# Split of the KV-cache page loads between the SP and Pool DMA queues: page semaphores, page-number registers and load order in the sample stick-breaking phase

A Trainium2 kernel in raw Bass, reviewed for correctness before it was run.

## The reference

~~~python
import math
import jax, jax.numpy as jnp
from jax import lax
import numpy as np
D_MODEL = 1024
BATCH = 1
SEQ = 512
DEPTH = 2
DEC_BATCH = 8
DEC_SEQ = 8
PAST_LEN = 1024
PAGE_SIZE = 128
N_A = DEPTH // 2
N_B = DEPTH - N_A
DN_HEADS = 6
DN_DK = 128
DN_DV = 128
DN_CONV = 4
DN_CHUNK = 64
DN_QKV = DN_HEADS * (2 * DN_DK + DN_DV)
DN_WIDTH = DN_HEADS * DN_DV
SB_HEADS = 12
SB_DH = 64
SB_WIDTH = SB_HEADS * SB_DH
SB_BIAS_INIT = -9.0
Q_BLOCK = 128
N_MEM = 256
MEM_HEADS = 4
MEM_DH = 64
MEM_WIDTH = MEM_HEADS * MEM_DH
D_FF = 2816
FFN_CONV = 3
EPS = 1e-6
A_DN_COLS = DN_QKV + DN_WIDTH + 2 * DN_HEADS
A_IN_COLS = A_DN_COLS + MEM_WIDTH
A_MIX = DN_WIDTH + MEM_WIDTH
B_IN_COLS = SB_WIDTH + MEM_WIDTH
B_MIX = SB_WIDTH + MEM_WIDTH
kernel_name = "yoco_deltanet_stickbreaking_decoder_step"
def rms_norm(x, gain):
    xf = x.astype(jnp.float32)
    y = xf * lax.rsqrt(jnp.mean(xf * xf, axis=-1, keepdims=True) + EPS)
    return (y * gain.astype(jnp.float32)).astype(x.dtype)
def l2_normalize(x):
    xf = x.astype(jnp.float32)
    return xf * lax.rsqrt(jnp.sum(xf * xf, axis=-1, keepdims=True) + EPS)
def causal_conv(x, state, w, b=None):
    width, t = w.shape[0], x.shape[1]
    xp = jnp.concatenate([state.astype(x.dtype), x], axis=1)
    y = xp[:, 0:t] * w[0]
    for i in range(1, width):
        y = y + xp[:, i:i + t] * w[i]
    if b is not None:
        y = y + b
    return y, xp[:, xp.shape[1] - (width - 1):]
def gated_delta_rule(q, k, v, beta, g, s0):
    bsz, t, nh, dk = q.shape
    dv = v.shape[-1]
    c = min(DN_CHUNK, t)
    n = -(-t // c)
    pad = n * c - t
    def prep(a):
        a = jnp.pad(a, [(0, 0), (0, pad)] + [(0, 0)] * (a.ndim - 2))
        a = a.reshape((bsz, n, c) + a.shape[2:])
        return jnp.moveaxis(a, 3, 1)
    q, k, v, beta, g = (prep(a) for a in (q * dk ** -0.5, k, v, beta, g))
    gc = jnp.cumsum(g, axis=-1)
    idx = jnp.arange(c)
    tril = idx[:, None] >= idx[None, :]
    strict = idx[:, None] > idx[None, :]
    gamma = jnp.exp(jnp.where(tril, gc[..., :, None] - gc[..., None, :], -jnp.inf))
    kb = k * beta[..., None]
    low = jnp.where(strict, jnp.einsum('bhncd,bhnsd->bhncs', kb, k) * gamma, 0.0)
    rhs = jnp.concatenate([v * beta[..., None], kb * jnp.exp(gc)[..., None]], axis=-1)
    sol = lax.linalg.triangular_solve(jnp.eye(c, dtype=low.dtype) + low, rhs,
                                      left_side=True, lower=True)
    u, w = sol[..., :dv], sol[..., dv:]
    attn = jnp.einsum('bhncd,bhnsd->bhncs', q, k) * gamma
    q_dec = q * jnp.exp(gc)[..., None]
    g_last = gc[..., -1]
    k_dec = k * jnp.exp(g_last[..., None] - gc)[..., None]
    def step(s, xs):
        u_c, w_c, attn_c, qd_c, kd_c, gl_c = xs
        v_new = u_c - jnp.einsum('bhcd,bhde->bhce', w_c, s)
        o = jnp.einsum('bhcd,bhde->bhce', qd_c, s) + jnp.einsum('bhcs,bhse->bhce', attn_c, v_new)
        s = s * jnp.exp(gl_c)[..., None, None] + jnp.einsum('bhcd,bhce->bhde', kd_c, v_new)
        return s, o
    xs = tuple(jnp.moveaxis(a, 2, 0) for a in (u, w, attn, q_dec, k_dec, g_last))
    s_final, o = lax.scan(step, s0, xs)
    o = jnp.transpose(o, (1, 0, 3, 2, 4)).reshape(bsz, n * c, nh, dv)[:, :t]
    return o, s_final
def deltanet_mixer(proj, conv_state, s0, conv_w, a_log, dt_bias, o_gain):
    bsz, t = proj.shape[:2]
    qkv, conv_new = causal_conv(proj[..., :DN_QKV], conv_state, conv_w)
    qkv = jax.nn.silu(qkv)
    hk = DN_HEADS * DN_DK
    q = l2_normalize(qkv[..., :hk].reshape(bsz, t, DN_HEADS, DN_DK))
    k = l2_normalize(qkv[..., hk:2 * hk].reshape(bsz, t, DN_HEADS, DN_DK))
    v = qkv[..., 2 * hk:].reshape(bsz, t, DN_HEADS, DN_DV).astype(jnp.float32)
    z = proj[..., DN_QKV:DN_QKV + DN_WIDTH].reshape(bsz, t, DN_HEADS, DN_DV).astype(jnp.float32)
    b_in = proj[..., DN_QKV + DN_WIDTH:DN_QKV + DN_WIDTH + DN_HEADS].astype(jnp.float32)
    a_in = proj[..., DN_QKV + DN_WIDTH + DN_HEADS:A_DN_COLS].astype(jnp.float32)
    beta = jax.nn.sigmoid(b_in)
    g = -jnp.exp(a_log.astype(jnp.float32)) * jax.nn.softplus(a_in + dt_bias.astype(jnp.float32))
    o, s_new = gated_delta_rule(q, k, v, beta, g, s0.astype(jnp.float32))
    o = rms_norm(o, o_gain) * jax.nn.silu(z)
    return o.reshape(bsz, t, DN_WIDTH).astype(proj.dtype), conv_new, s_new.astype(s0.dtype)
def memory_kv(mem, mem_norm, w_mem_kv):
    mn = rms_norm(mem[None], mem_norm[:, None, None, :])
    kv = jnp.einsum('lbmd,lde->lbme', mn, w_mem_kv)
    shp = kv.shape[:3] + (MEM_HEADS, MEM_DH)
    return kv[..., :MEM_WIDTH].reshape(shp), kv[..., MEM_WIDTH:].reshape(shp)
def memory_attend(q, mk, mv):
    bsz, t = q.shape[:2]
    qh = q.reshape(bsz, t, MEM_HEADS, MEM_DH)
    s = jnp.einsum('bthd,bmhd->bhtm', qh, mk).astype(jnp.float32) * (MEM_DH ** -0.5)
    p = jax.nn.softmax(s, axis=-1).astype(mv.dtype)
    return jnp.einsum('bhtm,bmhd->bthd', p, mv).reshape(bsz, t, MEM_WIDTH)
def conv_ffn(x, state, w_up, conv_w, conv_b, w_down):
    h, state_new = causal_conv(x @ w_up, state, conv_w, conv_b)
    y = jax.nn.gelu(h[..., :D_FF], approximate=True) * h[..., D_FF:]
    return y @ w_down, state_new
def stick_breaking_block(q, k, v, bias, q_pos, k_pos):
    z = jnp.einsum('bqhd,bkhd->bhqk', q, k).astype(jnp.float32) * (SB_DH ** -0.5)
    z = z + bias.astype(jnp.float32)[None, :, None, None]
    mask = k_pos[None, :] < q_pos[:, None]
    log_keep = jnp.where(mask, jax.nn.log_sigmoid(-z), 0.0)
    incl = lax.cumsum(log_keep, axis=3, reverse=True)
    excl = jnp.concatenate([incl[..., 1:], jnp.zeros_like(incl[..., :1])], axis=-1)
    wts = jnp.where(mask, jnp.exp(jax.nn.log_sigmoid(z) + excl), 0.0)
    return jnp.einsum('bhqk,bkhd->bqhd', wts.astype(v.dtype), v)
def stick_breaking(q, k, v, bias, q_pos, k_pos):
    bsz, tq = q.shape[:2]
    qb = min(Q_BLOCK, tq)
    n = -(-tq // qb)
    pad = n * qb - tq
    qp = jnp.pad(q, ((0, 0), (0, pad), (0, 0), (0, 0))).reshape(bsz, n, qb, SB_HEADS, SB_DH)
    qp = jnp.transpose(qp, (1, 0, 2, 3, 4))
    pp = jnp.pad(q_pos, (0, pad)).reshape(n, qb)
    out = lax.map(lambda a: stick_breaking_block(a[0], k, v, bias, a[1], k_pos), (qp, pp))
    return jnp.transpose(out, (1, 0, 2, 3, 4)).reshape(bsz, n * qb, SB_HEADS, SB_DH)[:, :tq]
def run_trunk(x, q_pos, mem_k, mem_v, dn_conv0, dn_s0, ffn_conv0, k_past, v_past, k_pos_past,
              norm_mix_pre, norm_mix_post, norm_ffn_pre, norm_ffn_post,
              w_in_a, w_out_a, dn_conv_w, dn_a_log, dn_dt_bias, dn_o_gain,
              kv_norm, w_kv, w_in_b, w_out_b, sb_bias,
              ffn_w_up, ffn_conv_w, ffn_conv_b, ffn_w_down):
    bsz, t = x.shape[:2]
    h = x
    dn_s_new, dn_conv_new, ffn_conv_new = [], [], []
    k_new = v_new = k_all = v_all = k_pos = None
    for l in range(DEPTH):
        xn = rms_norm(h, norm_mix_pre[l])
        if l < N_A:
            proj = xn @ w_in_a[l]
            dn_out, c_new, s_new = deltanet_mixer(proj[..., :A_DN_COLS], dn_conv0[l], dn_s0[l],
                                                  dn_conv_w[l], dn_a_log[l], dn_dt_bias[l], dn_o_gain[l])
            dn_conv_new.append(c_new)
            dn_s_new.append(s_new)
            mem_out = memory_attend(proj[..., A_DN_COLS:], mem_k[l], mem_v[l])
            mix = jnp.concatenate([dn_out, mem_out], axis=-1) @ w_out_a[l]
        else:
            j = l - N_A
            proj = xn @ w_in_b[j]
            q = proj[..., :SB_WIDTH].reshape(bsz, t, SB_HEADS, SB_DH)
            sb_out = stick_breaking(q, k_all, v_all, sb_bias[j], q_pos, k_pos).reshape(bsz, t, SB_WIDTH)
            mem_out = memory_attend(proj[..., SB_WIDTH:], mem_k[l], mem_v[l])
            mix = jnp.concatenate([sb_out, mem_out], axis=-1) @ w_out_b[j]
        h = h + rms_norm(mix, norm_mix_post[l])
        f, fc_new = conv_ffn(rms_norm(h, norm_ffn_pre[l]), ffn_conv0[l], ffn_w_up[l],
                             ffn_conv_w[l], ffn_conv_b[l], ffn_w_down[l])
        ffn_conv_new.append(fc_new)
        h = h + rms_norm(f, norm_ffn_post[l])
        if l == N_A - 1:
            kv = rms_norm(h, kv_norm) @ w_kv
            k_new = kv[..., :SB_WIDTH].reshape(bsz, t, SB_HEADS, SB_DH)
            v_new = kv[..., SB_WIDTH:].reshape(bsz, t, SB_HEADS, SB_DH)
            k_all = jnp.concatenate([k_past.astype(k_new.dtype), k_new], axis=1)
            v_all = jnp.concatenate([v_past.astype(v_new.dtype), v_new], axis=1)
            k_pos = jnp.concatenate([k_pos_past, q_pos])
    return (h, jnp.stack(dn_s_new), jnp.stack(dn_conv_new), jnp.stack(ffn_conv_new), k_new, v_new)
def setup_inputs(seed: int = 0) -> dict:
    key = jax.random.key(seed)
    ks = iter(jax.random.split(key, 48))
    f32 = jnp.float32
    def nrm(shape, scale=1.0):
        return jax.random.normal(next(ks), shape, f32) * scale
    def gain(shape):
        return 1.0 + nrm(shape, 0.02)
    n_pages = PAST_LEN // PAGE_SIZE
    n_used = DEC_BATCH * n_pages
    n_phys = n_used + max(1, n_used // 4)
    page_table = jax.random.permutation(next(ks), n_phys)[:n_used].reshape(DEC_BATCH, n_pages).astype(jnp.int32)
    dt = jnp.exp(jax.random.uniform(next(ks), (N_A, DN_HEADS), f32,
                                    minval=math.log(1e-3), maxval=math.log(1e-1)))
    return {
        "x_prompt": nrm((BATCH, SEQ, D_MODEL)),
        "x_sample": nrm((DEC_BATCH, DEC_SEQ, D_MODEL)),
        "mem_prompt": nrm((BATCH, N_MEM, D_MODEL)),
        "cache_k": nrm((n_phys, PAGE_SIZE, SB_HEADS, SB_DH)),
        "cache_v": nrm((n_phys, PAGE_SIZE, SB_HEADS, SB_DH)),
        "page_table": page_table,
        "cache_mem_k": nrm((DEPTH, DEC_BATCH, N_MEM, MEM_HEADS, MEM_DH)),
        "cache_mem_v": nrm((DEPTH, DEC_BATCH, N_MEM, MEM_HEADS, MEM_DH)),
        "state_dn": nrm((N_A, DEC_BATCH, DN_HEADS, DN_DK, DN_DV), 0.1),
        "state_dn_conv": nrm((N_A, DEC_BATCH, DN_CONV - 1, DN_QKV)),
        "state_ffn_conv": nrm((DEPTH, DEC_BATCH, FFN_CONV - 1, 2 * D_FF)),
        "norm_mix_pre": gain((DEPTH, D_MODEL)),
        "norm_mix_post": gain((DEPTH, D_MODEL)),
        "norm_ffn_pre": gain((DEPTH, D_MODEL)),
        "norm_ffn_post": gain((DEPTH, D_MODEL)),
        "w_in_a": nrm((N_A, D_MODEL, A_IN_COLS), D_MODEL ** -0.5),
        "w_out_a": nrm((N_A, A_MIX, D_MODEL), A_MIX ** -0.5),
        "dn_conv_w": nrm((N_A, DN_CONV, DN_QKV), DN_CONV ** -0.5),
        "dn_a_log": jnp.log(jax.random.uniform(next(ks), (N_A, DN_HEADS), f32, minval=1.0, maxval=16.0)),
        "dn_dt_bias": dt + jnp.log(-jnp.expm1(-dt)),
        "dn_o_gain": gain((N_A, DN_DV)),
        "kv_norm": gain((D_MODEL,)),
        "w_kv": nrm((D_MODEL, 2 * SB_WIDTH), D_MODEL ** -0.5),
        "w_in_b": nrm((N_B, D_MODEL, B_IN_COLS), D_MODEL ** -0.5),
        "w_out_b": nrm((N_B, B_MIX, D_MODEL), B_MIX ** -0.5),
        "sb_bias": SB_BIAS_INIT + nrm((N_B, SB_HEADS), 0.5),
        "mem_norm": gain((DEPTH, D_MODEL)),
        "w_mem_kv": nrm((DEPTH, D_MODEL, 2 * MEM_WIDTH), D_MODEL ** -0.5),
        "ffn_w_up": nrm((DEPTH, D_MODEL, 2 * D_FF), D_MODEL ** -0.5),
        "ffn_conv_w": nrm((DEPTH, FFN_CONV, 2 * D_FF), FFN_CONV ** -0.5),
        "ffn_conv_b": nrm((DEPTH, 2 * D_FF), 0.01),
        "ffn_w_down": nrm((DEPTH, D_FF, D_MODEL), D_FF ** -0.5),
    }
def reference(x_prompt, x_sample, mem_prompt, cache_k, cache_v, page_table, cache_mem_k, cache_mem_v,
              state_dn, state_dn_conv, state_ffn_conv,
              norm_mix_pre, norm_mix_post, norm_ffn_pre, norm_ffn_post,
              w_in_a, w_out_a, dn_conv_w, dn_a_log, dn_dt_bias, dn_o_gain,
              kv_norm, w_kv, w_in_b, w_out_b, sb_bias, mem_norm, w_mem_kv,
              ffn_w_up, ffn_conv_w, ffn_conv_b, ffn_w_down):
    weights = (norm_mix_pre, norm_mix_post, norm_ffn_pre, norm_ffn_post,
               w_in_a, w_out_a, dn_conv_w, dn_a_log, dn_dt_bias, dn_o_gain,
               kv_norm, w_kv, w_in_b, w_out_b, sb_bias,
               ffn_w_up, ffn_conv_w, ffn_conv_b, ffn_w_down)
    bp, tp = x_prompt.shape[:2]
    dtp = x_prompt.dtype
    mem_k_p, mem_v_p = memory_kv(mem_prompt, mem_norm, w_mem_kv)
    y_prompt, dn_s_p, dn_c_p, ffn_c_p, k_p, v_p = run_trunk(
        x_prompt, jnp.arange(tp, dtype=jnp.int32), mem_k_p, mem_v_p,
        jnp.zeros((N_A, bp, DN_CONV - 1, DN_QKV), dtp),
        jnp.zeros((N_A, bp, DN_HEADS, DN_DK, DN_DV), dtp),
        jnp.zeros((DEPTH, bp, FFN_CONV - 1, 2 * D_FF), dtp),
        jnp.zeros((bp, 0, SB_HEADS, SB_DH), dtp), jnp.zeros((bp, 0, SB_HEADS, SB_DH), dtp),
        jnp.zeros((0,), jnp.int32), *weights)
    bs, ts = x_sample.shape[:2]
    past_len = page_table.shape[1] * cache_k.shape[1]
    k_past = cache_k[page_table].reshape(bs, past_len, SB_HEADS, SB_DH)
    v_past = cache_v[page_table].reshape(bs, past_len, SB_HEADS, SB_DH)
    y_sample, dn_s_s, dn_c_s, ffn_c_s, k_s, v_s = run_trunk(
        x_sample, past_len + jnp.arange(ts, dtype=jnp.int32), cache_mem_k, cache_mem_v,
        state_dn_conv, state_dn, state_ffn_conv,
        k_past, v_past, jnp.arange(past_len, dtype=jnp.int32), *weights)
    return (y_prompt, y_sample, dn_s_p, dn_c_p, ffn_c_p, k_p, v_p, mem_k_p, mem_v_p,
            dn_s_s, dn_c_s, ffn_c_s, k_s, v_s)
_drawn_inputs = setup_inputs
def setup_inputs(seed=0):
    import zlib
    import numpy as np
    out = dict(_drawn_inputs(seed))
    spreads = {}
    factors = {'norm_ffn_post': 3.559,
     'dn_o_gain': 3.332,
     'kv_norm': 2.726,
     'mem_norm': 2.902,
     'ffn_conv_b': 5.122}
    for name, (base, spread) in spreads.items():
        noise = np.random.default_rng([zlib.crc32(name.encode()), seed]).standard_normal(out[name].shape)
        drawn = base * np.exp(spread * noise) if base else spread * noise
        out[name] = __import__('jax').numpy.asarray(drawn.astype(out[name].dtype))
    for name, factor in factors.items():
        out[name] = (out[name] * factor).astype(out[name].dtype)
    return out
~~~

## The kernel before

This version passed the check below.

Parts that the change does not touch are left out, as marked.

~~~python
from contextlib import ExitStack
import numpy as np
import concourse.bass as bass
from concourse import mybir
from concourse.alu_op_type import AluOpType as ALU
ACT = mybir.ActivationFunctionType
F32 = mybir.dt.float32
F32R = mybir.dt.float32r
I32 = mybir.dt.int32
AX_X = mybir.AxisListType.X
P = 128
D_MODEL = 1024
KD = D_MODEL // P
SEQ = 512
DEC_B, DEC_T = 8, 8
NS = DEC_B * DEC_T
NT = SEQ + NS
HALF = NT // 2
DN_H = 6
QKV = 3 * DN_H
DN_TAPS, FF_TAPS = 4, 3
FF = 2816 // P
SB_H, DH = 12, 64
SBC = SB_H * DH // P
MEMC = 2
N_MEM = 256
PAGES = 8
NC = PAGES + 1
QC = 2 * DEC_T
ZW = PAGES * P + NS
SLOT = KD * P
THIRDS = [KD, KD, FF - 2 * KD]
NEG = -1.0e30
EPS = 1e-6
EXP_LN = "natural_log_exp_and_others"
SILU, GELU = "silu_and_others", "gelu_apprx_tanh_and_others"
NCH = SEQ // P
KVR = SBC * NT + NCH * SBC * P + SBC * P
ARENA = (QKV + DN_H + 2 * KD) * NT + KVR
CH = ARENA // NT
LEVELS = 7
LEVELS_S = 3
# ... lines 43 to 58 left out
SETS = 6
def block_of(k, g):
    pair, kind = k // 3 * 2, k % 3
    return (pair + kind // 2, g) if kind != 1 else (pair + g // 2, 4 + g % 2)
def constants():
# ... lines 64 to 73 left out
    new = neg((col // DEC_T == batch) & (col % DEC_T < row % DEC_T)).reshape(P, -1)
    pick = f(np.array([[[2 * block_of(k, r // 32)[1] + r % 16 // 8 == h for h in range(SB_H)] for k in range(2)]
                       for r in range(P)])).reshape(P, -1)
    sb = np.concatenate([f(s >= t), neg(s < t), np.zeros((P, SEQ - P), np.float32), new, pick], 1)
    return common, dn, sb
UNIT_PLAN = [("in_a", QKV + DN_H + MEMC), ("out_a", KD), ("up0", 2 * FF), ("down0", 3 * KD), ("k", SBC), ("v", SBC),
             ("in_b", SBC + MEMC), ("out_b", KD), ("up1", 2 * FF), ("down1", 3 * KD), ("mem0", 4), ("mem1", 4)]
UNITS = dict(UNIT_PLAN)
PLAIN = ("mem0", "mem1")
XSPLIT = [("in_a", KD), ("out_a", KD), ("up0", 2 * KD), ("down0", FF), ("k", 2 * KD), ("in_b", KD), ("out_b", KD), ("up1", 2 * KD),
# ... lines 84 to 99 left out
GAINS = ["mem0", "mem1", "mix_pre0", "mix_post0", "ffn_pre0", "ffn_post0", "kv", "mix_pre1", "mix_post1",
         "ffn_pre1", "ffn_post1"]
def build(nc, d):
    with ExitStack() as ctx:
        def sb(name, *shape, dt=F32):
            return ctx.enter_context(nc.sbuf_tensor(name, list(shape), dt))
        def sem(name):
            return ctx.enter_context(nc.semaphore(name))
        PB = ctx.enter_context(nc.psum_tensor("PB", [P, 8, 512], F32))
# ... lines 109 to 111 left out
        BIG, MIX, XN = (QKV + DN_H), (QKV + DN_H) + KD, (QKV + DN_H) + 2 * KD
# ... lines 113 to 148 left out
        CSB = P + SEQ + SETS * NS + 2 * SB_H
        sq = allv[:, BIG - 2:BIG, :]
        A, R = slice(0, KD), slice(MIX, XN)
        M, U, Z = slice(BIG, MIX), slice(KD, 2 * KD), slice(2 * KD, BIG)
        PLACE = {"in_a": (Z, R, M), "out_a": (M, R, M), "k": (U, R, M), "in_b": (A, Z, A), "out_b": (M, R, M)}
# ... lines 154 to 156 left out
        AHEAD = 6
# ... lines 158 to 162 left out
        PLACE = {n: (allv[:, x, :], parts[h.start, h.stop], parts[lo.start, lo.stop]) for n, (x, h, lo) in PLACE.items()}
# ... lines 164 to 199 left out
        kv_stored, mkv_stored, queries = sem("kv_stored"), sem("mkv_stored"), sem("queries")
        mem_k_in, mem_v_in = ([sem(f"mem_{x}_in{g}") for g in range(2)] for x in "kv")
        hid = sem("hid")
        ba_done, ba_out = sem("ba_done"), sem("ba_out")
# ... lines 204 to 217 left out
        NORMS = ["mix_pre0", "mem", "mix_post0", "ffn_pre0", "ffn_post0", "kv", "mix_post1", "ffn_pre1", "ffn_post1"]
        RSTDS = [1 if n in ("mix_pre0", "mem") else 2 for n in NORMS]
        stat = {n: sum(RSTDS[:i + 1]) for i, n in enumerate(NORMS)}
        SQUARES = [0 if "post" in n else KD * r for n, r in zip(NORMS, RSTDS)]
        POSTS = [n for n in NORMS if "post" in n]
        EARLY = [2 if n.startswith("mix") else 1 for n in POSTS]
        early = {n: sum(EARLY[:i]) for i, n in enumerate(POSTS)}
        PART = [slice(b * HALF, (b + 1) * HALF) for b in range(2)]
        squares = {n: sum(SQUARES[:i]) for i, n in enumerate(NORMS)}
        xflat = xnT[:, :, :].rearrange("p c n -> p (c n)")
        HW = DN_H * P
# ... lines 229 to 245 left out
        G = range(2)
# ... lines 247 to 292 left out
        MEM_SLOTS = [0, 1, 0, 1, 2, 3, 0, 1]
        MEM_TURN = [1, 1, 2, 2, 1, 1, 3, 3]
# ... lines 295 to 299 left out
        MEM_LOADS, LOADS = 16 * 5, 16 * 11
# ... lines 301 to 349 left out
        HID = {n: (i + 1) * 2 * KD for i, n in enumerate(["mix_post0", "ffn_post0", "mix_post1", "ffn_post1"])}
        def post_buffer(k):
            return sqsum if k == 0 else (sqone, sqtwo)[k % 2]
        ADDED, SQS = KD - 1, KD + 2
# ... lines 354 to 400 left out
        PRE = {"in_a": "mix_pre0", "up0": "ffn_pre0", "up1": "ffn_pre1", "k": "kv", "in_b": "mix_pre1"}
# ... lines 402 to 435 left out
        def act_turn(act, name, post, dst, then):
# ... lines 437 to 457 left out
            def late_scaled():
                act_post(act, post, 1)
                act_scaled(act, post, k, 1, dst, 1).then_inc(evacuated, n)
            if not then:
                late_squares()
                late_scaled()
# ... lines 464 to 479 left out
        def dve_turn(dve, name, post, src, then):
            wide, end = name.startswith("out"), UNIT0[name] + UNITS[name]
            s0 = HID[post] - 2 * KD
            for b in range(2):
                dve.wait_ge(rstd_ready, stat[post] - 1 + b)
                for k in range(KD + 2):
                    if k < KD:
                        if k == KD - 2 and wide:
                            dve.wait_ge(evacuated if b else half_out, end - 1 if b else early[post] + 1)
                        if k == KD - 1:
                            dve.wait_ge(evacuated if b else half_out, end if b else early[post] + (2 if wide else 1))
                        nc.vector.tensor_tensor(src[:, k, PART[b]], src[:, k, PART[b]], rstd[:, PART[b]], ALU.mult).then_inc(scaled, 1)
                    if 0 < k <= KD:
                        dve.wait_ge(scaled, s0 + KD * b + k)
                        nc.vector.tensor_tensor(hT[:, k - 1, PART[b]], hT[:, k - 1, PART[b]], src[:, k - 1, PART[b]],
                                                ALU.add).then_inc(hid, 1)
                    if then and k >= 2:
                        x_lo_half(dve, then, b, k - 2)
                    if b == 0 and k == 2:
                        if then:
                            dve_lo(dve, name, 0, 0, UNITS[name])
                        if wide:
                            dve_sum(dve, post, KD - 2, 1)
                    if b == 0 and k == 4 and then:
                        dve_lo(dve, name, 0, 1, UNITS[name])
        def act_hi(act, name, i, k, first=0):
            u = UNIT0[name] + first + k
            act.wait_ge(w_full[k], 16 * i + (u // 2 + 1) * 16)
            if not isinstance(i, int) or 2 * i + u > 1:
                act.wait_ge(unit_done, 2 * i + (u - 1))
            nc.scalar.activation(wparts[:, 0, k, :], ring[:, k, :], ACT.Copy).then_inc(hi_ready, 1)
# ... lines 511 to 532 left out
        def products(pe, name, dst, k, c, block, start, stop):
            _, h, lo = PLACE[name]
            pe.wait_ge(xlo, XLO0[name] + c + 1)
            for part, x in ((0, h), (0, lo), (1, h)):
                for b in range(2):
                    row_ = hi_at(name, c) if x is h else c
                    last = nc.tensor.matmul(dst(b), wparts[:, part, k, block * P:(block + 1) * P],
                                            x[:, row_, b * HALF:(b + 1) * HALF], start=start and part == 0 and x is h,
                                            stop=stop and part == 1)
            return last
        def products_half(pe, name, dst, k, c, block, b, start, stop):
            _, h, lo = PLACE[name]
            for part, x in ((0, h), (0, lo), (1, h)):
                row_ = hi_at(name, c) if x is h else c
                last = nc.tensor.matmul(dst, wparts[:, part, k, block * P:(block + 1) * P], x[:, row_, PART[b]],
                                        start=start and part == 0 and x is h, stop=stop and part == 1)
            return last
        def pe_out_end(pe, name, post):
            u0, s0 = UNIT0[name], SPLIT0[name]
            for b in range(2):
                for k in range(2):
# ... lines 554 to 556 left out
                    for c in range(KD):
                        last = products_half(pe, name, PB[:, 2 * b + k, 0:HALF], k, c, c, b, c == 0, c == KD - 1)
                        if b == 1 and k == 0 and c == 2:
                            pe_post(pe, post, 0)
                            last = None
# ... lines 562 to 577 left out
        def pe_turn(pe, name, post):
# ... lines 579 to 585 left out
            def chunk(b, k, c):
                if c == 0 and b == 0:
                    pe.wait_ge(lo_ready, s0 + k + 1)
                    if wide or k:
                        pe.wait_ge(half_out, early[post] + (k + 1 if wide else 1))
                    else:
                        pe.wait_ge(evacuated, u0 - 3)
                if c == 0 and b == 1:
                    pe.wait_ge(evacuated, u0 - (1 - k if wide else 3 * (1 - k)))
                pe.wait_ge(xlo, XLO0[name] + KD * b + c + 1)
                last = products_half(pe, name, PB[:, 2 * b + k, 0:HALF], k, c, c, b, c == 0, c == KD - 1)
                if b and c == KD - 1:
                    last.then_inc(unit_done, 1)
            for b, lag in enumerate((3, 4)):
                for c in range(KD + lag):
                    if c < KD:
                        stats(b, c)
                        chunk(b, 0, c)
                    if b == 0 and c == 2:
                        pe_post(pe, post, 1)
                    if c >= lag:
# ... lines 607 to 623 left out
        def pe_split(pe, name, pairs=None, end=None, between=None):
# ... lines 625 to 631 left out
            def turn_v(i, k, first=False):
                pe.wait_ge(evacuated, 2 * i + (u0 + k + 1))
                if not first:
                    pe.wait_ge(v_read, 2 * i + k)
                for t in range(NCH + 1):
# ... lines 637 to 677 left out
        def dve_normed(dve, name, u, dst, scale=None):
            k = u % 2
            dve.wait_ge(rstd_ready, stat["mix_pre0" if name == "in_a" else "kv"])
            dve.wait_ge(unit_done, UNIT0[name] + u + 1)
            for b in range(2):
# ... lines 683 to 689 left out
        def row(a, c, lo=0, hi=NT):
            if isinstance(c, int):
                return a[:, c, lo:hi]
            return a[:, bass.ds(c, 1), lo:hi].rearrange("p a n -> p (a n)")
# ... lines 694 to 718 left out
        def dve_down(dve, name, post, then):
            for w in range(3 * KD - 2):
                dve_lo(dve, name, 0, w % 2, w // 2 * 2 + 2)
                if w % 3 == 2 and w // 3:
                    dve_sum(dve, post, w // 3)
            dve_turn(dve, name, post, downv, then)
# ... lines 725 to 855 left out
        TILES = [(P, 0, NCH), (NS, NCH, NCH + 1)]
# ... lines 857 to 969 left out
        def tile_of(i, rows_, c, h0, h1):
            if isinstance(c, int):
                return tok[0:rows_, i, c, h0:h1]
            return tok[0:rows_, i, bass.ds(c, 1), h0:h1].rearrange("p a h -> p (a h)")
        def dn_pe(pe, s, c, before, levels, T, sample):
# ... lines 975 to 977 left out
            S_ = s["pe"].sem
# ... lines 979 to 992 left out
            for g in G:
                nc.tensor.matmul(bank(4 + g, T, T), ones[0:T, 0:T], heads(ib, g, T, T), start=True,
                                 stop=True).then_inc(S_, mark(f"bb{g}"))
            def kk(g):
                wait("dve", f"kn{g}")
# ... lines 998 to 1052 left out
            for g in G:
# ... lines 1054 to 1058 left out
                last.then_inc(S_, mark(f"wt{g}"))
            if not sample:
                for g in G:
                    wait("act", f"wt{g}")
# ... lines 1063 to 1090 left out
            for g in G:
                wait("act", f"wt{g}")
                for h in range(3 * g, 3 * g + 3):
                    dst = bank(4 + g)[:, h - 3 * g, :]
                    halves_ = dst.rearrange("p (x b t) -> p b x t", x=2, b=DEC_B)
                    for b in range(DEC_B):
                        nc.tensor.matmul(halves_[:, b, :, :], S8[h][:, b, :], qw[:, h, b, :, :], start=h == 3 * g and b == 0, stop=False)
                    last = nc.tensor.matmul(dst[:, T:], vb[0:T, h, :], TT[0:T, h, 0:T], start=False,
                                            stop=h == 3 * g + 2)
# ... lines 1100 to 1129 left out
        def dn_act(act, s, c, before, levels, T, sample, cols):
# ... lines 1131 to 1155 left out
            for l in range(1, levels):
                for g in G:
                    wait("pe", f"m{l}_{g}")
                    nc.scalar.activation(heads(M1, g, T, T), bank(g, T, T), ACT.Copy).then_inc(S_, mark(f"m{l}_{g}"))
            if not sample:
                for g in G:
                    wait("pe", f"wt{g}")
# ... lines 1163 to 1190 left out
        def dn_dve(dve, s, c, before, levels, T, sample, cols, out):
# ... lines 1192 to 1211 left out
            def lb(g):
                wait("pe", f"bb{g}")
                wait("dve", f"lt{g}")
                nc.vector.tensor_tensor(heads(LT, g, T, T), heads(LT, g, T, T), bank(4 + g, T, T), ALU.mult).then_inc(S_, mark(f"lb{g}"))
# ... lines 1216 to 1238 left out
            for l in range(1, levels):
# ... lines 1240 to 1250 left out
                if l <= 2:
                    kd(l - 1)
            if not sample:
                for h in range(DN_H):
                    g = h // 3
# ... lines 1256 to 1289 left out
        def dn_pool(pool, s, c, before, levels, T, sample, vcols):
# ... lines 1291 to 1320 left out
            nc.gpsimd.tensor_tensor(qdec[:, :, 0:T], qn[:, :, 0:T], eg[:, :, 0:T], ALU.mult).then_inc(S_, mark("qd"))
            if not sample:
                return
            pool.wait_ge(mem_w[1], 16 * MEM_TURN[7])
# ... lines 1325 to 1329 left out
        def dn_cols(c):
            def f(part, g):
                r = bigv[:, DN_H * part + 3 * g:DN_H * part + 3 * g + 3, :]
                return r[:, :, SEQ:NT] if isinstance(c, int) else r[:, :, bass.ds(c * P, P)]
            return f
        def dn_pairs(c):
            def f(g):
                r = bigv[:, 0:2 * DN_H, SEQ:NT] if isinstance(c, int) else bigv[:, 0:2 * DN_H, bass.ds(c * P, P)]
                return r.rearrange("p (a h) n -> p a h n", a=2)[:, :, 3 * g:3 * g + 3, :]
            return f
# ... lines 1340 to 1527 left out
            pool.wait_ge(m_asked, layer + 1)
        PAIRS = SB_H // 2
        hd = steps("hd", dict(pe="c00 c01 c02 c10 c11 c12 z0 z1 z2 z3 z4 z5 v", act="w0 w1 a0 l0 a1 l1 o",
                              dve="d00 d01 d02 d10 d11 d12 e0 e1 e2 e3 e4 e5 m0 m1 x0 x1"))
        st = steps("st", dict(pe="r t0 t1 t2 zn a0 a1", act="xw t0 t2 m y0 y1 yn xe xl o0 o1", dve="d t1 k n s c"))
        zoff = [0, 512, 896, 1152]
        zP = [xs_[:, 0:1280], xs_[:, 1280:2560], xs_[:, 2560:3840],
              mkv[:, :, :, :, :].rearrange("p l w c n -> p (l w c n)")[:, 0:1280]]
        sP = [stats[:, 0:1280], stats[:, 1280:2560]]
        col_in_bank = [0, 0, 0, 384]
        GROUPS = [(0,), (1, 3), (2,)]
        FILLS = [f"c{e}{i}" for e in range(2) for i in range(3)] + [f"z{i}" for i in range(6)] + ["v"]
        PAST = PAGES * P
        zS, sS = membuf[:, 0:ZW], membuf[:, ZW:2 * ZW]
        wT = membuf[:, 2 * ZW:2 * ZW + NC * P].rearrange("p (c r) -> p c r", c=NC)
        oS = membuf[:, 3328:3328 + 2 * P]
        qz = big[:, 12288:12288 + DEC_B * SBC * 32].rearrange("p (b f x) -> p b f x", b=DEC_B, f=SBC)
        SLOTS, GRAN = 6, 2048
        page_in = {kind: [sem(f"{kind}page_in{i}") for i in range(SLOTS)] for kind in "kv"}
        page_used = sem("page_used")
        q_ready, bias_ready = sem("q_ready"), sem("bias_ready")
        grans = [("k", 0, x % 2, x // 2) for x in range(4)]
        for k in range(SETS):
            if k + 1 < SETS:
                grans += [("k", k + 1, x % 2, x // 2) for x in range(4)]
            grans += [("v", k, x // 2, x % 2) for x in range(4)]
        gran_no = {g: n for n, g in enumerate(grans)}
        gran_pages = [8 if g[1] % 3 == 1 else 4 for g in grans]
        def slot(n):
            return big[:, n % SLOTS * GRAN:(n % SLOTS + 1) * GRAN]
        def landed(n):
            return 16 * sum(gran_pages[m] for m in range(n % SLOTS, n + 1, SLOTS) if grans[m][0] == grans[n][0])
        def gran_cols(n, g):
            k = grans[n][1]
            if k % 3 == 1:
                return slot(n).rearrange("p (r c n) -> p r c n", r=2, c=4)[:, g // 2, :, g % 2 * P:(g % 2 + 1) * P]
            return slot(n).rearrange("p (c n) -> p c n", c=4)[:, :, g * P:(g + 1) * P]
        def fill_no(p, name):
            at = FILLS.index(name)
            if p == PAIRS - 1 and name == "v":
                at -= 6
            return 6 + 13 * p + at if p >= 0 else at - 6
        def filling(n):
            if n < 6:
                return -1, FILLS[6 + n]
            p, at = divmod(n - 6, 13)
            return p, "v" if p == PAIRS - 1 and at == 6 else FILLS[at]
        def bank_of(p, name):
            return fill_no(p, name) % 4
        def wait_bank(pe, p, name):
# ... lines 1578 to 1603 left out
        def pe_head_c(pe, p, e):
            s = hd["pe"]
            pe.wait_ge(hd["dve"].sem, hd["dve"].at(f"x{e}", p - 1))
            for i, js in enumerate(GROUPS):
                wait_bank(pe, p, f"c{e}{i}")
                for j in js:
                    r, behind = region(bank_of(p, f"c{e}{i}"), j), range(j + 1, NCH)
                    last = nc.tensor.matmul(r, suffix, zreg(sP[e], j), start=True, stop=not behind)
                    for jj in behind:
                        last = nc.tensor.matmul(r[:, (jj - j) * P:], ones, zreg(sP[e], jj), start=False, stop=jj == NCH - 1)
# ... lines 1614 to 1616 left out
            pe.wait_ge(hd["act"].sem, hd["act"].at("w1", p))
            wait_bank(pe, p, "v")
            for j in range(NCH):
                for e, half in enumerate(halves_of):
                    last = nc.tensor.matmul(PB[half, bank_of(p, "v"), j * P:SEQ], vtok[:, j, p * P + half.start:p * P + half.stop],
                                            zreg(zbuf(p, e), j), start=j == 0, stop=j == NCH - 1)
            last.then_inc(s.sem, s.mark("v"))
        def pe_set_z(pe, k):
            S = st["pe"]
            if k == 0:
                pe.wait_ge(q_ready, 1)
            for span in range(2):
                if k and span == 0:
                    pe.wait_ge(st["act"].sem, st["act"].at("t0", k - 1))
                if k and span == 1:
                    pe.wait_ge(st["dve"].sem, st["dve"].at("t1", k - 1))
                for bb in range(2):
                    n = gran_no["k", k, bb, span]
                    pe.wait_ge(page_in["k"][n % SLOTS], landed(n))
                    for g in range(4):
                        pair, f = block_of(k, g)
                        last = nc.tensor.matmul(PB[32 * g:32 * g + 32, 4 + span, :].rearrange("p (c n) -> p c n", c=4),
                                                qz[:, 2 * pair + bb, f, :], gran_cols(n, g), start=bb == 0, stop=bb == 1)
                    last.then_inc(page_used, 1)
            if k:
                pe.wait_ge(st["act"].sem, st["act"].at("t2", k - 1))
            for g in range(4):
                pair, f = block_of(k, g)
                last = nc.tensor.matmul(PB[32 * g:32 * g + 32, 7, 0:NS],
                                        qblk[:, f, 2 * pair:2 * pair + 2, :].rearrange("p b x -> p (b x)"),
                                        kvT[:, f, SEQ:NT], start=True, stop=True)
            last.then_inc(S.sem, S.mark("zn"))
        def pe_set_r(pe, k):
            S = st["pe"]
            pe.wait_ge(st["act"].sem, st["act"].at("o1", k))
            for bb in range(2):
                last = nc.tensor.transpose(PB[:, 6, (2 + bb) * P:(3 + bb) * P], oS[:, bb * P:(bb + 1) * P], ident)
            last.then_inc(S.sem, S.mark("r"))
        def pe_set_t(pe, k):
            S = st["pe"]
            pe.wait_ge(st["act"].sem, st["act"].at("xw", k))
            for u in range(2):
                for c in range(4):
                    last = nc.tensor.transpose(PB[:, 4 + u, c * P:(c + 1) * P], zS[:, (4 * u + c) * P:(4 * u + c + 1) * P],
                                               ident)
                last.then_inc(S.sem, S.mark(f"t{u}"))
            nc.tensor.transpose(PB[0:NS, 7, 0:P], zS[:, PAST:ZW], ident).then_inc(S.sem, S.mark("t2"))
        def pe_set_a(pe, k, bb):
            S = st["pe"]
            if bb == 0:
                pe.wait_ge(st["dve"].sem, st["dve"].at("t1", k))
                pe.wait_ge(st["act"].sem, st["act"].at("m", k))
            else:
                pe.wait_ge(st["act"].sem, st["act"].at("yn", k))
            for span in range(2):
                n = gran_no["v", k, bb, span]
                pe.wait_ge(page_in["v"][n % SLOTS], landed(n))
                for c in range(4):
                    for g in range(4):
                        last = nc.tensor.matmul(PB[32 * g:32 * g + 32, 6 + bb, 0:P], wT[:, 4 * span + c, 32 * g:32 * g + 32],
                                                gran_cols(n, g)[:, c, :], start=span == 0 and c == 0, stop=False)
                last.then_inc(page_used, 1)
            for g in range(4):
                f = block_of(k, g)[1]
                last = nc.tensor.matmul(PB[32 * g:32 * g + 32, 6 + bb, 0:P], wT[0:NS, PAGES, 32 * g:32 * g + 32],
                                        vnew64[0:NS, f * P:(f + 1) * P], start=False, stop=True)
            last.then_inc(S.sem, S.mark(f"a{bb}"))
        def pe_sb(pe):
            hd["pe"].skip(pe, -1, "c00", "c01", "c02", "c10", "c11", "c12")
            st["pe"].skip(pe, -1, "r", "t0", "t1", "t2")
            pe_set_z(pe, 0)
            pe_pair_z(pe, 0)
            hd["pe"].skip(pe, -1, "v")
            st["pe"].skip(pe, -1, "a0", "a1")
            for p in range(PAIRS):
# ... lines 1692 to 1722 left out
        def act_set_t(act, k):
            S = st["act"]
# ... lines 1725 to 1729 left out
        def act_set_m(act, k):
            S = st["act"]
            act.wait_ge(st["pe"].sem, st["pe"].at("r", k + 1))
            pair, f0 = block_of(k, 0)
            for e in range(2):
                half = slice(64 * e, 64 * e + 64)
                for bb in range(2):
                    x = 16 * bb + 8 * e
                    src = PB[half, 6, (2 + bb) * P:(3 + bb) * P]
                    if k % 3 == 1:
                        dst = mixT[half, f0:f0 + 2, SEQ:NT].rearrange("p f (r b t) -> p r b f t", b=2, t=DEC_T)[
                            :, pair:pair + 2, bb, :, :]
                        src = src.rearrange("p (r f x) -> p r f x", r=2, x=32)[:, :, :, x:x + DEC_T]
                    else:
                        dst = mixT[half, 0:4, SEQ + (2 * pair + bb) * DEC_T:SEQ + (2 * pair + bb + 1) * DEC_T]
                        src = src.rearrange("p (f x) -> p f x", x=32)[:, :, x:x + DEC_T]
                    last = nc.scalar.activation(dst, src, ACT.Copy)
            last.then_inc(S.sem, S.mark("m"))
        def act_set_y(act, k):
            S = st["act"]
            bias = sbias[:, k % 3 % 2:k % 3 % 2 + 1]
            for span in range(2):
                act.wait_ge(page_used, gran_no["k", k, 1, span] + 1)
                nc.scalar.activation(zS[:, 512 * span:512 * span + 512], PB[:, 4 + span, :], ACT.Identity,
                                     bias=bias).then_inc(S.sem, S.mark(f"y{span}"))
            act.wait_ge(st["pe"].sem, st["pe"].at("zn", k - 1))
            nc.scalar.activation(zS[:, PAST:ZW], PB[:, 7, 0:NS], ACT.Identity, bias=bias).then_inc(S.sem, S.mark("yn"))
        def act_set_s(act, k):
            S = st["act"]
# ... lines 1759 to 1762 left out
        def act_set_w(act, k):
            S = st["act"]
            act.wait_ge(st["dve"].sem, st["dve"].at("d", k))
            nc.scalar.activation(zS, zS, ACT.Exp).then_inc(S.sem, S.mark("xw"))
        def act_set_o(act, k, bb):
            S = st["act"]
            act.wait_ge(st["pe"].sem, st["pe"].at(f"a{bb}", k))
            nc.scalar.activation(oS[:, bb * P:(bb + 1) * P], PB[:, 6 + bb, 0:P], ACT.Copy).then_inc(S.sem, S.mark(f"o{bb}"))
        def act_sb(act):
            hd["act"].skip(act, -1, "w0", "w1")
# ... lines 1773 to 1837 left out
        def dve_set_t(dve, k):
            S = st["dve"]
            dve.wait_ge(st["pe"].sem, st["pe"].at("t1", k))
            nc.vector.tensor_copy(wT[:, 4:8, :], PB[:, 5, :].rearrange("p (c r) -> p c r", c=4)).then_inc(S.sem, S.mark("t1"))
        def dve_set_k(dve, k):
            S = st["dve"]
# ... lines 1844 to 1848 left out
        def dve_set_s(dve, k):
            S = st["dve"]
            dve.wait_ge(st["act"].sem, st["act"].at("xl", k - 1))
            nc.vector.tensor_tensor(sS, sS, zS, ALU.max).then_inc(S.sem, S.mark("s"))
        def dve_set_c(dve, k):
            S = st["dve"]
# ... lines 1855 to 1857 left out
        def dve_set_d(dve, k):
            S = st["dve"]
# ... lines 1860 to 1892 left out
        def page_loader(eng):
            page_at = {}
            def page_number(at):
                return eng.value_load(pages[0:1, at:at + 1])
            def keep_pages(*pairs):
                for at in [a for a in page_at if a // (2 * PAGES) not in pairs]:
                    del page_at[at]
                for pair in pairs:
                    for at in range(2 * pair * PAGES, 2 * (pair + 1) * PAGES):
                        if at not in page_at:
                            page_at[at] = page_number(at)
            def page_loads(n):
                kind, k, bb, span = grans[n]
                cache = d[f"{kind}pages"]
                pair, f0 = block_of(k, 0)
                wide = 256 if k % 3 == 1 else 512
                to = slot(n).rearrange("p (c n) -> p c n", n=wide)
                if n >= SLOTS:
                    eng.wait_ge(page_used, n - SLOTS + 1)
                for x in range(gran_pages[n]):
                    at = (2 * (pair + x // 4) + bb) * PAGES + 4 * span + x % 4
                    eng.dma_start(to[:, x, :], cache[bass.ds(page_at[at], 1), :, f0 * P:f0 * P + wide].rearrange(
                        "a p n -> p (a n)")).then_inc(page_in[kind][n % SLOTS], 16)
            return keep_pages, page_loads
        def pool_values(pool):
            keep_pages, page_loads = page_loader(pool)
            for n, (kind, k, bb, span) in enumerate(grans):
                if kind == "v":
                    if (bb, span) == (0, 0) and k in (0, 2, 3):
                        keep_pages(*{0: (0, 1), 2: (1, 2), 3: (2, 3)}[k])
                    page_loads(n)
        def pool_queries(pool):
            nc.gpsimd.memset(qz[:, :, :, :], 0.0).then_inc(po.sem, po.inc())
            pool.wait_ge(po.sem, po.value)
            by_pair = qz[:, :, :, :].rearrange("p (r b) f x -> p r b f x", b=2)
            for e in range(2):
                half = slice(64 * e, 64 * e + 64)
                for bb in range(2):
                    src = mixT[half, 0:SBC, SEQ:NT].rearrange("p f (r b t) -> p r b f t", b=2, t=DEC_T)
                    last = nc.gpsimd.tensor_copy(by_pair[half, :, bb, :, 16 * bb + 8 * e:16 * bb + 8 * e + 8],
                                                 src[:, :, bb, :, :])
            last.then_inc(q_ready, 1)
        def mem_place(layer, which):
            if which == 0:
                return lambda i, k: [(mkv[:, layer, 0, k, :], PB[:, k, 0:N_MEM])]
            return lambda i, k: [(mkv[:, layer, 1, :, k * P:(k + 1) * P], PB[:, k, 0:N_MEM].rearrange("p (t n) -> p t n", t=2))]
        def dve_v(dve, u):
            col = slice(u * P, (u + 1) * P)
# ... lines 1941 to 2056 left out
        def _(dve):
# ... lines 2058 to 2079 left out
            dve.wait_ge(gated, 2 + QKV)
            dn_run(dve, "dve", dn_dve, lambda c: (dn_cols(c), (lambda g: mixT[:, 3 * g:3 * g + 3, SEQ:NT]) if isinstance(c, int)
                                                 else (lambda g: mixT[:, 3 * g:3 * g + 3, bass.ds(c * P, P)])),
                   lambda i, value: dve_mem_kv(dve, i, value))
# ... lines 2084 to 2103 left out
        def _(pool):
# ... lines 2105 to 2122 left out
                pool.wait_ge(po.sem, po.value)
                nc.gpsimd.tensor_copy(mask4[32 * x:32 * x + 32, :],
                                      same8[32 * x:32 * x + 32, 32 * x:32 * x + 32:DEC_T]).then_inc(po.sem, po.inc())
            pool.wait_ge(po.sem, po.value)
            pool.wait_ge(tk_dve, 5)
            pool.wait_ge(unit_done, UNIT0["out_a"])
            dn_run(pool, "pool", dn_pool, lambda c: ((bigv[:, 2 * DN_H:3 * DN_H, SEQ:NT] if isinstance(c, int)
                                                      else bigv[:, 2 * DN_H:3 * DN_H, bass.ds(c * P, P)]),),
                   lambda i, value: pool_mem_kv(pool, i, value))
            pool.wait_ge(dn_s["dve"].sem, dn_s["dve"].at("oz1"))
            pool_mem(pool, 0)
            for layer in range(2):
                if layer:
                    pool.dma_start(pconst[:, 0:CSB], d["c_sb"]).then_inc(consts_b, 16)
                    pool.wait_ge(evacuated, UNIT0["in_b"] + UNITS["in_b"])
                    pool.wait_ge(v_read, SBC)
                    pool_mem(pool, 1)
                    pool_queries(pool)
                    pool_values(pool)
                pool.wait_ge(hid, HID[f"mix_post{layer}"])
                if layer:
                    pool.wait_ge(kv_stored, 16 * 3)
                nc.gpsimd.memset(rawp[:, :, 0:FF_TAPS - 1], 0.0).then_inc(pads_zeroed, 1)
                pool.wait_ge(state_in, 16 * (layer + 1))
                pool.wait_ge(dnconv_out if layer == 0 else ffconv_out, 16)
                pool_conv(pool, f"up{layer}", FF_TAPS, 2 * FF)
                pool.wait_ge(tail_kept, 2 + QKV + 2 * FF * (layer + 1))
                pool.dma_start(d["o_ffconv"][layer], cnew[:, :]).then_inc(ffconv_out, 16)
                if not layer:
                    pool.wait_ge(pads_ready, QKV + 2 * FF)
                    pool.dma_start(cstate[:, :], d["ff_state"][1]).then_inc(state_in, 16)
            pool.wait_ge(ffconv_out, 32)
        @block.sync
        def _(sp):
            def load(s, dst, src):
                sp.dma_start(dst, src).then_inc(s, 16)
            def unit_of(name, u, k):
# ... lines 2160 to 2183 left out
            def feed(name, first=0, count=None):
                n = UNITS[name] if count is None else count
                def pair(i, first):
                    u0, s0 = UNIT0[name] + first, SPLIT0[name] + first
                    for k in range(2):
                        sp.wait_ge(lo_ready, 2 * i + (s0 + k - 1))
                        r = 2 * i + (u0 + k)
                        src = d["w8"][r] if isinstance(r, int) else d["w8"][bass.ds(r, 1), :, :].rearrange("a p n -> p (a n)")
                        sp.dma_start(ring[:, k, :], src).then_inc(w_full[k], 16)
                if first == 0:
# ... lines 2194 to 2234 left out
            feed("out_a", first=2, count=KD - 2)
            feed("up0")
            feed("down0")
            feed("k")
            feed("v")
            feed("in_b")
            sp.wait_ge(evacuated, UNIT0["in_b"])
            sp.wait_ge(v_read, SBC)
            sp.dma_start(d["o_k"], kvT[:, :, :]).then_inc(kv_stored, 16)
            sp.dma_start(d["o_v"], vtok[:, :, :]).then_inc(kv_stored, 16)
            sp.dma_start(d["o_vs"], vnew64[0:NS, :]).then_inc(kv_stored, 16)
            sp.wait_ge(unit_done, UNIT0["out_b"])
            for g in range(2):
                mem_k_load(1, g)
            for g in range(2):
                mem_v_load(1, g)
            feed("out_b", count=2)
            keep_pages, page_loads = page_loader(sp)
            keep_pages(0, 1)
            for n in range(3):
                page_loads(n)
            sp.wait_ge(m_mixed, nth(1, NCH))
            for n in range(3, len(grans)):
                kind, k, bb, span = grans[n]
                if kind == "k":
                    if (bb, span) == (0, 0) and k in (3, 4):
                        keep_pages(*{3: (1, 2), 4: (2, 3)}[k])
                    page_loads(n)
            feed("out_b", first=2, count=KD - 2)
            feed("up1")
            feed("down1")
            for b in range(2):
                for k in range(0, KD, 2):
                    sp.wait_ge(hid, HID["ffn_post1"] - 2 * KD + KD * b + k + 2)
                    store(sp, d["o_y"][k:k + 2, :, PART[b]].rearrange("c p n -> p c n"), hT[:, k:k + 2, PART[b]])
            sp.wait_ge(kv_stored, 16 * 3)
            sp.wait_ge(stored, n_stored[0])
def kernel(**inputs):
    from concourse.bacc import Bacc
    from concourse.bass_utils import run_bass_kernel_spmd
    x = {n: np.asarray(a) for n, a in inputs.items()}
    A = np.ascontiguousarray
    nu = D_MODEL // P
    def units(w):
        return w.reshape(nu, P, -1, P).transpose(2, 1, 0, 3).reshape(-1, P, nu * P)
# ... lines 2280 to 2303 left out
    arrays = {
        "xT": A(np.concatenate([x["x_prompt"].reshape(SEQ, -1), x["x_sample"].reshape(NS, -1)]).T.reshape(nu, P, NT)),
        "memT": A(x["mem_prompt"][0].T.reshape(nu, P, N_MEM)),
        "w8": np.concatenate([units(parts[n]) if n in parts else down_units(x["ffn_w_down"][int(n[-1])])
                              for n, _ in UNIT_PLAN]),
        "w_ba": A(wa[:, zcols:zcols + 2 * DN_H].reshape(nu, P, 2 * DN_H).transpose(1, 0, 2)),
# ... lines 2310 to 2329 left out
    d = {n: nc.dram_tensor(f"in_{n}", a.shape, mybir.dt.from_np(a.dtype), kind="ExternalInput").ap() for n, a in arrays.items()}
    d.update({n: nc.dram_tensor(n, s, F32, kind="ExternalOutput").ap() for n, s in outs.items()})
# ... lines 2332 to 2352 left out
~~~

## The change

The paged K and V cache is streamed through six shared slots of `big`, filled by two DMA queues. Previously SP loaded all K granules and Pool all V granules. Now SP loads the wide ones (four pages of 512 columns) and Pool the narrow ones (`k % 3 == 1`, eight pages of 256 columns), so the granules with many small transfers sit on one queue. The arrival semaphores become one set per queue, and each queue keeps only the page numbers its own sets need.

~~~diff
--- before.py
+++ after.py
@@ -1542,9 +1542,9 @@
         wT = membuf[:, 2 * ZW:2 * ZW + NC * P].rearrange("p (c r) -> p c r", c=NC)
         oS = membuf[:, 3328:3328 + 2 * P]
         qz = big[:, 12288:12288 + DEC_B * SBC * 32].rearrange("p (b f x) -> p b f x", b=DEC_B, f=SBC)
         SLOTS, GRAN = 6, 2048
-        page_in = {kind: [sem(f"{kind}page_in{i}") for i in range(SLOTS)] for kind in "kv"}
+        page_in = [[sem(f"{q}page_in{i}") for i in range(SLOTS)] for q in ("sp_", "pool_")]
         page_used = sem("page_used")
         q_ready, bias_ready = sem("q_ready"), sem("bias_ready")
         grans = [("k", 0, x % 2, x // 2) for x in range(4)]
         for k in range(SETS):
@@ -1552,12 +1552,14 @@
                 grans += [("k", k + 1, x % 2, x // 2) for x in range(4)]
             grans += [("v", k, x // 2, x % 2) for x in range(4)]
         gran_no = {g: n for n, g in enumerate(grans)}
         gran_pages = [8 if g[1] % 3 == 1 else 4 for g in grans]
+        def narrow(n):
+            return int(grans[n][1] % 3 == 1)
         def slot(n):
             return big[:, n % SLOTS * GRAN:(n % SLOTS + 1) * GRAN]
         def landed(n):
-            return 16 * sum(gran_pages[m] for m in range(n % SLOTS, n + 1, SLOTS) if grans[m][0] == grans[n][0])
+            return 16 * sum(gran_pages[m] for m in range(n % SLOTS, n + 1, SLOTS) if narrow(m) == narrow(n))
         def gran_cols(n, g):
             k = grans[n][1]
             if k % 3 == 1:
                 return slot(n).rearrange("p (r c n) -> p r c n", r=2, c=4)[:, g // 2, :, g % 2 * P:(g % 2 + 1) * P]
@@ -1631,9 +1633,9 @@
                 if k and span == 1:
                     pe.wait_ge(st["dve"].sem, st["dve"].at("t1", k - 1))
                 for bb in range(2):
                     n = gran_no["k", k, bb, span]
-                    pe.wait_ge(page_in["k"][n % SLOTS], landed(n))
+                    pe.wait_ge(page_in[narrow(n)][n % SLOTS], landed(n))
                     for g in range(4):
                         pair, f = block_of(k, g)
                         last = nc.tensor.matmul(PB[32 * g:32 * g + 32, 4 + span, :].rearrange("p (c n) -> p c n", c=4),
                                                 qz[:, 2 * pair + bb, f, :], gran_cols(n, g), start=bb == 0, stop=bb == 1)
@@ -1669,9 +1671,9 @@
             else:
                 pe.wait_ge(st["act"].sem, st["act"].at("yn", k))
             for span in range(2):
                 n = gran_no["v", k, bb, span]
-                pe.wait_ge(page_in["v"][n % SLOTS], landed(n))
+                pe.wait_ge(page_in[narrow(n)][n % SLOTS], landed(n))
                 for c in range(4):
                     for g in range(4):
                         last = nc.tensor.matmul(PB[32 * g:32 * g + 32, 6 + bb, 0:P], wT[:, 4 * span + c, 32 * g:32 * g + 32],
                                                 gran_cols(n, g)[:, c, :], start=span == 0 and c == 0, stop=False)
@@ -1911,16 +1913,16 @@
                     eng.wait_ge(page_used, n - SLOTS + 1)
                 for x in range(gran_pages[n]):
                     at = (2 * (pair + x // 4) + bb) * PAGES + 4 * span + x % 4
                     eng.dma_start(to[:, x, :], cache[bass.ds(page_at[at], 1), :, f0 * P:f0 * P + wide].rearrange(
-                        "a p n -> p (a n)")).then_inc(page_in[kind][n % SLOTS], 16)
+                        "a p n -> p (a n)")).then_inc(page_in[narrow(n)][n % SLOTS], 16)
             return keep_pages, page_loads
-        def pool_values(pool):
+        def pool_narrow(pool):
             keep_pages, page_loads = page_loader(pool)
             for n, (kind, k, bb, span) in enumerate(grans):
-                if kind == "v":
-                    if (bb, span) == (0, 0) and k in (0, 2, 3):
-                        keep_pages(*{0: (0, 1), 2: (1, 2), 3: (2, 3)}[k])
+                if narrow(n):
+                    if (kind, bb, span) == ("k", 0, 0):
+                        keep_pages(*{1: (0, 1), 4: (2, 3)}[k])
                     page_loads(n)
         def pool_queries(pool):
             nc.gpsimd.memset(qz[:, :, :, :], 0.0).then_inc(po.sem, po.inc())
             pool.wait_ge(po.sem, po.value)
@@ -2137,9 +2139,9 @@
                     pool.wait_ge(evacuated, UNIT0["in_b"] + UNITS["in_b"])
                     pool.wait_ge(v_read, SBC)
                     pool_mem(pool, 1)
                     pool_queries(pool)
-                    pool_values(pool)
+                    pool_narrow(pool)
                 pool.wait_ge(hid, HID[f"mix_post{layer}"])
                 if layer:
                     pool.wait_ge(kv_stored, 16 * 3)
                 nc.gpsimd.memset(rawp[:, :, 0:FF_TAPS - 1], 0.0).then_inc(pads_zeroed, 1)
@@ -2249,17 +2251,17 @@
             for g in range(2):
                 mem_v_load(1, g)
             feed("out_b", count=2)
             keep_pages, page_loads = page_loader(sp)
-            keep_pages(0, 1)
+            keep_pages(0)
             for n in range(3):
                 page_loads(n)
             sp.wait_ge(m_mixed, nth(1, NCH))
             for n in range(3, len(grans)):
                 kind, k, bb, span = grans[n]
-                if kind == "k":
-                    if (bb, span) == (0, 0) and k in (3, 4):
-                        keep_pages(*{3: (1, 2), 4: (2, 3)}[k])
+                if not narrow(n):
+                    if (kind, bb, span) == ("k", 0, 0):
+                        keep_pages(block_of(k, 0)[0], *([1] if k == 3 else []))
                     page_loads(n)
             feed("out_b", first=2, count=KD - 2)
             feed("up1")
             feed("down1")
~~~

## The check

The check is the build for the chip, then a run in the instruction-level simulator with its race detector on. The run must end, and the outputs must be finite and agree with the reference within bounds. The ways it can end:

A. it passes
B. a data race: two accesses to the same memory (SBUF, PSUM or DRAM) that nothing orders, a PSUM bank conflict among them
C. a semaphore race: a wait that different increments can meet, or an increment or clear that is not ordered with a wait and can change what the wait sees
D. deadlock or hang: instructions wait on each other for ever, whether the build finds the cycle, the simulator stops, or the run times out
E. NaN or inf turns up in an output or on the way
F. wrong values: finite, but they differ from the reference by more than the check allows
G. a read of memory that was never written or still holds another tile's data, or an access out of bounds
H. the build refuses the kernel: no space, an operand or instruction that the hardware rules do not allow, or a check of the builder such as low-precision accumulation
I. the chip stops the program with an error

## The review, before the run

**Order of granules.** `grans` gives k0 = 0–3, k1 = 4–7, v0 = 8–11, k2 = 12–15, v1 = 16–19, k3 = 20–23, v2 = 24–27, k4 = 28–31, v3 = 32–35, k5 = 36–39, v4 = 40–43, v5 = 44–47. Pool now loads 4–7, 16–19, 28–31 and 40–43, and SP loads the rest.

**Least trusted: Pool's first two granules.** `page_loads` waits on `page_used` only `if n >= SLOTS`. Granules 4 and 5 therefore have no wait of their own. They write `big[:, 8192:10240]` and `big[:, 10240:12288]`.

In the old version SP issued both, and only after `sp.wait_ge(m_mixed, nth(1, NCH))`. SP may issue just three granules before that wait. Columns from 6144 up are thus treated as busy until layer 1's memory attention has mixed its last tile.

Pool's old first granule was 8, gated by `page_used >= 3`. Its first write to slot 3 or above was granule 9, gated by `page_used >= 4`. That needs granule 3, which SP loads after `m_mixed`. The old Pool path inherited the guard through PE; the new one does not.

Pool's own waits before `pool_narrow` are `evacuated` for in_b, `v_read`, whatever `pool_mem(pool, 1)` waits for, and `po.sem`. The visible tail of `pool_mem` is `pool.wait_ge(m_asked, layer + 1)`. By its name this covers the queries being posed, not the values being read and mixed.

The in_b operand `Z` is rows 16–23, columns 9216–13824, so `evacuated` settles that older use. But SP issues `mem_k_load(1, g)` and `mem_v_load(1, g)` only after `unit_done` reaches `UNIT0["out_b"]`, which suggests their destinations reuse in_b's operand rows. Columns 0–6144 are excluded, since granules 0–2 land there at once. That points to the upper slots.

The Trainium skill's "DMA: Bandwidth & Descriptors" says that issuing from different engines orders nothing and that only completion semaphores do. SP's `m_mixed` wait therefore does not protect Pool's writes. The layout of the memory buffers is not shown. The race is absent only if nothing live sits in 8192–12288, or if `m_asked` already means its last read.

**Later reuse of slots: safe.** For n ≥ 6, `eng.wait_ge(page_used, n - SLOTS + 1)` requires granule n−6 to be consumed. PE consumes it only after its `landed` wait, so cross-queue rewrites are ordered.

**Semaphore counts: safe.** `page_in[narrow(n)]` has one issuing queue per semaphore. `landed` filters on `narrow(m) == narrow(n)` and adds 4 or 8 pages × 16. Slot 4, for example, gives Pool's granule 4 a target of 128 and granule 16 a target of 256. SP's granule 10 there targets 64 on its own semaphore. Refills follow consumption, so no later DMA can fill an earlier count.

**Page numbers: safe.** SP holds pair 0 for k0 and v0, then pair 1 at granule 12. At 20 it holds pairs 2 and 1, covering k3, v2 and v3, and pair 3 at 36. Pool holds (0,1) for k1/v1 and (2,3) for k4/v4. No key is missing, and at most 32 values are live per engine, as before.

**Deadlock: none found.** Both queues go upward through one global order, and PE's `page_used` order is unchanged. SP's granule 12 needs Pool's granule 6, which needs only granule 0.

**Shapes and numerics: unchanged.** Source slices, slot views and matmuls are the same. `qz` starts at 12288, just past slot 5.

A: 17%, B: 73%, C: 2%, D: 3%, E: 1%, F: 2%, G: 1%, H: 1%, I: 0%.

Forecast: B.

## The result

The version failed with a data race.

~~~text
RaceCondition: Single-core race (core 0)
WRITE(arena) without proper synchronization with prior op READ(arena) which is PE instruction #7023, but this WRITE is only synchronized with PE instructions through #6970. The current op is SDMA packets on SWDGE queue 0 (qPoolDynamic) engines 0,1,2,3,4,5,6,7,8,9,10,11,12,13,14,15 (#5 on engine 0).
Prior Instruction I-3858 :  PE Matmult out=[dt.float32@PB_set+262656:[[4096, 32], [1, 256]]] in=[dt.float32@arena_set+8192:[[30336, 128], [1, 256]], dt.float32@qmblk_set+192:[[512, 128], [1, 32]]] start_tensor_calc=True stop_tensor_calc=False tile_size=(128, 32) tile_position=(0, 64) 
Current Instruction I-11155 :  PL DMACopy out=[dt.float32@arena_set+8192:[[30336, 128], [1, 256]], R64[Pool_bcreg0_lo:Pool_bcreg0_hi]] in=[dt.float32@in_kpages_set:R[Pool_tmp_11153][[768, 128], [1, 256]], R64[Pool_bcreg0_lo:Pool_bcreg0_hi]] queue=qPoolDynamic mode=Copy oob_is_err=True cce_op=AluOpType.bypass single_packet=False ant_dge_precooked=False  update:S[pool_page_in4]+=16
~~~

## The repair

A later version passed the same check. Against the failing version:

~~~diff
--- before.py
+++ after.py
@@ -1912,18 +1912,19 @@
                 if n >= SLOTS:
                     eng.wait_ge(page_used, n - SLOTS + 1)
                 for x in range(gran_pages[n]):
                     at = (2 * (pair + x // 4) + bb) * PAGES + 4 * span + x % 4
                     eng.dma_start(to[:, x, :], cache[bass.ds(page_at[at], 1), :, f0 * P:f0 * P + wide].rearrange(
                         "a p n -> p (a n)")).then_inc(page_in[narrow(n)][n % SLOTS], 16)
             return keep_pages, page_loads
         def pool_narrow(pool):
             keep_pages, page_loads = page_loader(pool)
+            pool.wait_ge(m_mixed, nth(1, NCH))
             for n, (kind, k, bb, span) in enumerate(grans):
                 if narrow(n):
                     if (kind, bb, span) == ("k", 0, 0):
                         keep_pages(*{1: (0, 1), 4: (2, 3)}[k])
                     page_loads(n)
         def pool_queries(pool):
             nc.gpsimd.memset(qz[:, :, :, :], 0.0).then_inc(po.sem, po.inc())
             pool.wait_ge(po.sem, po.value)
             by_pair = qz[:, :, :, :].rearrange("p (r b) f x -> p r b f x", b=2)
~~~

## Why

**The fault.** `page_loads` waits for room only under `if n >= SLOTS:`. Granules 0 to 5 therefore need some other line to say that their slots are free.

The order in `grans` puts set 1's K granules at n = 4 to 7, and set 1 is narrow because `k % 3 == 1`. After the change Pool issues them, and granule 4 is the first that `pool_narrow` reaches. Its slot is 4 % 6 = 4, which starts at column 4 × 2048 = 8192 of `big`. Granule 5 has the same gap in slot 5, which starts at column 10240.

Before the change SP issued both, after `sp.wait_ge(m_mixed, nth(1, NCH))`. SP sends only granules 0 to 2 ahead of that line, so slots 3 to 5 stood behind it.

Pool's old first granules needed no such line. Granule 8 writes slot 2 after `page_used` reaches 3. Granule 9 writes slot 3 only after `page_used` reaches 4, which needs granule 3, and SP loads that after `m_mixed`. The new Pool path begins in slot 4 and has neither guard. SP's wait stalls SP's stream and does nothing to Pool's first granules.

**The message.** The write goes to `arena_set+8192`, 256 columns on 128 partitions, from `in_kpages`, on `qPoolDynamic`, and it updates `pool_page_in4`. That is the first page (x = 0) of a narrow K granule in slot 4. Of the four Pool granules in slot 4 (4, 16, 28, 40), only 4 and 28 are K. Granule 28 waits for `page_used` to reach 23, which ties it to much later PE work, so this is granule 4.

The earlier read is a PE matmul over the same 256 columns with 32 columns of `qmblk`. It writes `PB_set+262656`. With 4096 elements per partition that is partition 64, column 512, hence bank 1. The width equals `N_MEM` and the other operand is a query block, which fits a score matmul of memory attention reading its keys. Pool's write is ordered only after PE instruction #6970, and the read is #7023. Nothing that Pool waited for before this write covers that read.

**The repair.** One line does the work: `pool.wait_ge(m_mixed, nth(1, NCH))` at the head of `pool_narrow`. It gives Pool the same condition that SP already has, so granules 4 and 5 cannot be issued until `m_mixed` reaches that count, which by its name means that layer 1's memory attention has mixed its last tile. This is a real ordering, not a way to quiet the checker. It need stand only once. Granules 6 and 7 write slots 0 and 1, which SP may fill early anyway, and every later granule in slots 3 to 5 waits through `page_used` for the slot's previous granule.

The split by `narrow`, the per-queue `page_in` semaphores, the filter in `landed` and the new `keep_pages` calls all remain in the version that passed. The split is what moved granules 4 and 5 out from behind SP's wait, but with the new line it can stay. The semaphores, the filter and the `keep_pages` calls have no part in the fault.

**Not settled.** The code that places the memory keys in `arena` is left out, so how far the live region extends is unknown. The message shows only the 256 columns from 8192, and whether slot 5 also held live data is not shown. Which of Pool's waits accounts for #6970 is not shown either.

## On a chip

It could do real harm: if Pool's page arrives before PE has read the memory keys, the scores are computed from cache data, and nothing in the printed code would notice. This rests on the race message, which shows no ordering between the two, and on the Trainium skill's "Trainium Architecture — The Big Picture", which calls unsynchronised access by independent engines a real hazard. Whether the timing would bring it about was not run.

## The review in hindsight

The review named the cause, the granule, the slot and the missing wait, and chose the right letter. The deciding step was the comparison of guards: "The old Pool path inherited the guard through PE; the new one does not." It followed granule 9 back through `page_used` to granule 3 and SP's `m_mixed` wait, having already seen that granules 4 and 5 skip the only wait in `page_loads`.

Two side arguments were weaker. The review placed the live data by guessing that the loads "reuse in_b's operand rows". The rows it cited, 16 to 23, are columns 9216 to 13824, and the flagged bytes start at 8192, in row 14. In `PLACE`, in_b's other range is `A`, rows 0 to 7, which does not reach there either. The position of SP's wait, after granule 2, was the sound evidence that slots 3 and up were busy.

It also named "the values being read and mixed" as what `m_asked` might not cover, though it left open any last read. The read that was caught uses `qmblk` and 256 columns, so it looks like the earlier score step on the keys.

## What to carry to other kernels

When work moves from one queue to another, list every wait that stood before it in the old queue's program, and find each one again in the new queue. A wait directly holds back the engine that executes it; another queue inherits it where that queue waits for something that comes after it. Where a ring of buffers skips its reuse wait for the first trips, check who used those bytes before the ring began, and check it again whenever the first trips change hands or order.
